# Second-block sums of the FFN up-projection (the T4 operand): moved from VectorE adds to accumulating Pool DMAs, with the sum counts and Pool queue order adjusted

A Trainium2 kernel in raw Bass, reviewed for correctness before it was run.

## The reference

~~~python
import jax, jax.numpy as jnp
from jax import lax
import numpy as np
import math
D_MODEL = 1024
BATCH = 1
SEQ = 256
DEPTH = 1
CHUNK = 64
MEM_LEN = 256
FOX_HEADS = 8
FOX_HEAD_DIM = 64
FOX_WIDTH = FOX_HEADS * FOX_HEAD_DIM
POOL_WIDTH = D_MODEL - FOX_WIDTH
POOL_WINDOWS = (2, 4, 8, 16)
POOL_GROUPS = len(POOL_WINDOWS)
POOL_GROUP_DIM = POOL_WIDTH // POOL_GROUPS
IN_COLS = 3 * FOX_WIDTH + POOL_WIDTH + FOX_HEADS
MEM_HEADS = 4
MEM_HEAD_DIM = 128
MEM_WIDTH = MEM_HEADS * MEM_HEAD_DIM
D_FF = ((-(-8 * D_MODEL // 3) + 255) // 256) * 256
Q_BLOCK = 128
EPS = 1e-6
def rmsnorm(x, g):
    xf = x.astype(jnp.float32)
    y = xf * lax.rsqrt(jnp.mean(xf * xf, axis=-1, keepdims=True) + EPS)
    return (y * g.astype(jnp.float32)).astype(x.dtype)
def forgetting_attention(q, k, v, f_logit):
    c = jnp.cumsum(jax.nn.log_sigmoid(f_logit.astype(jnp.float32)), axis=-1)
    scale = FOX_HEAD_DIM ** -0.5
    S = q.shape[2]
    outs = []
    for start in range(0, S, Q_BLOCK):
        end = start + Q_BLOCK
        qb = q[:, :, start:end]
        kb = k[:, :, :end]
        vb = v[:, :, :end]
        s = jnp.einsum('bhqd,bhkd->bhqk', qb, kb, preferred_element_type=jnp.float32) * scale
        s = s + c[:, :, start:end, None] - c[:, :, None, :end]
        qpos = start + jnp.arange(Q_BLOCK)
        kpos = jnp.arange(end)
        s = jnp.where(kpos[None, :] <= qpos[:, None], s, -jnp.inf)
        p = jax.nn.softmax(s, axis=-1)
        outs.append(jnp.einsum('bhqk,bhkd->bhqd', p.astype(vb.dtype), vb))
    return jnp.concatenate(outs, axis=2)
def multiscale_pool(p, w_pool, pool_scale):
    B, S, _ = p.shape
    pf = p.astype(jnp.float32).reshape(B, S, POOL_GROUPS, POOL_GROUP_DIM)
    cs = jnp.concatenate([jnp.zeros((B, 1, POOL_GROUPS, POOL_GROUP_DIM), jnp.float32),
                          jnp.cumsum(pf, axis=1)], axis=1)
    t = jnp.arange(S)
    outs = []
    for g, w in enumerate(POOL_WINDOWS):
        csg = cs[:, :, g]
        lower = jnp.pad(csg, ((0, 0), (w - 1, 0), (0, 0)))[:, :S]
        cnt = jnp.minimum(t + 1, w).astype(jnp.float32)[None, :, None]
        mixed = (csg[:, 1:] - lower) / cnt - pf[:, :, g]
        outs.append(jnp.einsum('bsc,cd->bsd', mixed, w_pool[g].astype(jnp.float32)))
    y = jnp.concatenate(outs, axis=-1) * pool_scale.astype(jnp.float32)
    return y.astype(p.dtype)
def head_split(t, n_heads, head_dim):
    B, S, _ = t.shape
    return t.reshape(B, S, n_heads, head_dim)
def first_inputs(seed: int = 0) -> dict:
    key = jax.random.key(seed)
    ks = jax.random.split(key, 24)
    f32 = jnp.float32
    D = D_MODEL
    def nrm(k, shape, fan_in):
        return jax.random.normal(k, shape, f32) * (fan_in ** -0.5)
    def gain(k, shape):
        return 1.0 + 0.05 * jax.random.normal(k, shape, f32)
    return {
        "x": jax.random.normal(ks[0], (BATCH, SEQ, D), f32),
        "mem": jax.random.normal(ks[1], (BATCH, MEM_LEN, D), f32),
        "g_mix": gain(ks[2], (DEPTH, D)),
        "w_in": nrm(ks[3], (DEPTH, D, IN_COLS), D),
        "b_forget": 3.0 + 0.5 * jax.random.normal(ks[4], (DEPTH, FOX_HEADS), f32),
        "g_q_fox": gain(ks[5], (DEPTH, FOX_HEAD_DIM)),
        "g_k_fox": gain(ks[6], (DEPTH, FOX_HEAD_DIM)),
        "w_pool": nrm(ks[7], (DEPTH, POOL_GROUPS, POOL_GROUP_DIM, POOL_GROUP_DIM), POOL_GROUP_DIM),
        "pool_scale": gain(ks[8], (DEPTH, POOL_WIDTH)),
        "w_out": nrm(ks[9], (DEPTH, D, D), D),
        "g_mem_q": gain(ks[10], (DEPTH, D)),
        "g_mem_kv": gain(ks[11], (DEPTH, D)),
        "w_mem_q": nrm(ks[12], (DEPTH, D, MEM_WIDTH), D),
        "w_mem_kv": nrm(ks[13], (DEPTH, D, 2 * MEM_WIDTH), D),
        "g_q_mem": gain(ks[14], (DEPTH, MEM_HEAD_DIM)),
        "g_k_mem": gain(ks[15], (DEPTH, MEM_HEAD_DIM)),
        "w_mem_out": nrm(ks[16], (DEPTH, MEM_WIDTH, D), MEM_WIDTH),
        "g_ffn": gain(ks[17], (DEPTH, D)),
        "w_gate_up": nrm(ks[18], (DEPTH, D, 2 * D_FF), D),
        "w_down": nrm(ks[19], (DEPTH, D_FF, D), D_FF),
    }
def first_block(x, mem, g_mix, w_in, b_forget, g_q_fox, g_k_fox, w_pool, pool_scale, w_out,
              g_mem_q, g_mem_kv, w_mem_q, w_mem_kv, g_q_mem, g_k_mem, w_mem_out,
              g_ffn, w_gate_up, w_down):
    B, S, _ = x.shape
    h = x
    for l in range(DEPTH):
        xn = rmsnorm(h, g_mix[l])
        z = jnp.einsum('bsd,dc->bsc', xn, w_in[l])
        q = z[..., :FOX_WIDTH]
        k = z[..., FOX_WIDTH:2 * FOX_WIDTH]
        v = z[..., 2 * FOX_WIDTH:3 * FOX_WIDTH]
        p_in = z[..., 3 * FOX_WIDTH:3 * FOX_WIDTH + POOL_WIDTH]
        f_logit = z[..., 3 * FOX_WIDTH + POOL_WIDTH:] + b_forget[l]
        q = rmsnorm(head_split(q, FOX_HEADS, FOX_HEAD_DIM), g_q_fox[l]).transpose(0, 2, 1, 3)
        k = rmsnorm(head_split(k, FOX_HEADS, FOX_HEAD_DIM), g_k_fox[l]).transpose(0, 2, 1, 3)
        v = head_split(v, FOX_HEADS, FOX_HEAD_DIM).transpose(0, 2, 1, 3)
        fox = forgetting_attention(q, k, v, f_logit.transpose(0, 2, 1))
        fox = fox.transpose(0, 2, 1, 3).reshape(B, S, FOX_WIDTH)
        pool = multiscale_pool(p_in, w_pool[l], pool_scale[l])
        h = h + jnp.einsum('bsc,cd->bsd', jnp.concatenate([fox, pool], axis=-1), w_out[l])
        hn = rmsnorm(h, g_mem_q[l])
        mn = rmsnorm(mem, g_mem_kv[l])
        mq = rmsnorm(head_split(jnp.einsum('bsd,dc->bsc', hn, w_mem_q[l]), MEM_HEADS, MEM_HEAD_DIM), g_q_mem[l])
        mkv = jnp.einsum('bmd,dc->bmc', mn, w_mem_kv[l])
        mk = rmsnorm(head_split(mkv[..., :MEM_WIDTH], MEM_HEADS, MEM_HEAD_DIM), g_k_mem[l])
        mv = head_split(mkv[..., MEM_WIDTH:], MEM_HEADS, MEM_HEAD_DIM)
        sc = jnp.einsum('bshd,bmhd->bhsm', mq, mk, preferred_element_type=jnp.float32) * (MEM_HEAD_DIM ** -0.5)
        pm = jax.nn.softmax(sc, axis=-1).astype(mv.dtype)
        mo = jnp.einsum('bhsm,bmhd->bshd', pm, mv).reshape(B, S, MEM_WIDTH)
        h = h + jnp.einsum('bsc,cd->bsd', mo, w_mem_out[l])
        hn = rmsnorm(h, g_ffn[l])
        gu = jnp.einsum('bsd,df->bsf', hn, w_gate_up[l])
        act = jax.nn.silu(gu[..., :D_FF]) * gu[..., D_FF:]
        h = h + jnp.einsum('bsf,fd->bsd', act, w_down[l])
    return h
DEPTH_2 = 2
N_A_LAYERS = DEPTH_2 // 2
N_B_LAYERS = DEPTH_2 - N_A_LAYERS
HEAD_DIM = 64
N_HEADS = D_MODEL // (2 * HEAD_DIM)
D_FF_2 = 2816
CONV_WIDTH = 3
NORM_EPS = 1e-6
def rmsnorm_2(x, g):
    xf = x.astype(jnp.float32)
    y = xf * lax.rsqrt(jnp.mean(xf * xf, axis=-1, keepdims=True) + NORM_EPS)
    return (y * g.astype(jnp.float32)).astype(x.dtype)
def swiglu(x, w_gu, w_down):
    gate, up = jnp.split(x @ w_gu, 2, axis=-1)
    return (jax.nn.silu(gate) * up) @ w_down
def short_gated_conv(xn, w_in, conv_k, w_out):
    b_gate, c_gate, z = jnp.split(xn @ w_in, 3, axis=-1)
    u = c_gate * z
    rhs = conv_k[:, None, :].astype(u.dtype)
    conv = lax.conv_general_dilated(
        u, rhs, window_strides=(1,), padding=[(CONV_WIDTH - 1, 0)],
        dimension_numbers=('NWC', 'WIO', 'NWC'), feature_group_count=u.shape[-1])
    return (b_gate * conv) @ w_out
def alibi_slopes(n_heads):
    return 2.0 ** (-8.0 * jnp.arange(1, n_heads + 1, dtype=jnp.float32) / n_heads)
def shared_kv(h, kv_norm_g, w_kv):
    Bsz, S, _ = h.shape
    k_flat, v_flat = jnp.split(rmsnorm_2(h, kv_norm_g) @ w_kv, 2, axis=-1)
    k = k_flat.reshape(Bsz, S, N_HEADS, 2, HEAD_DIM)
    v = v_flat.reshape(Bsz, S, N_HEADS, 2 * HEAD_DIM)
    return k, v
def diff_attention(xn, k, v, w_q, lam_params, subln_g, w_o, lambda_init):
    Bsz, S, _ = xn.shape
    q = (xn @ w_q).reshape(Bsz, S, N_HEADS, 2, HEAD_DIM)
    lp = lam_params.astype(jnp.float32)
    lam = jnp.exp(jnp.sum(lp[0] * lp[1])) - jnp.exp(jnp.sum(lp[2] * lp[3])) + lambda_init
    scale = HEAD_DIM ** -0.5
    n_blocks = S // Q_BLOCK
    q_blocks = q.reshape(Bsz, n_blocks, Q_BLOCK, N_HEADS, 2, HEAD_DIM).swapaxes(0, 1)
    slopes = alibi_slopes(N_HEADS)
    kpos = jnp.arange(S)
    def one_block(args):
        q_blk, start = args
        qpos = start + jnp.arange(Q_BLOCK)
        dist = (qpos[:, None] - kpos[None, :]).astype(jnp.float32)
        s = jnp.einsum('bqhcd,bkhcd->bhcqk', q_blk, k,
                       preferred_element_type=jnp.float32) * scale
        s = s - slopes[None, :, None, None, None] * dist
        s = jnp.where(dist >= 0, s, -jnp.inf)
        p = jax.nn.softmax(s, axis=-1)
        a = p[:, :, 0] - lam * p[:, :, 1]
        return jnp.einsum('bhqk,bkhe->bqhe', a, v)
    o = lax.map(one_block, (q_blocks, jnp.arange(n_blocks) * Q_BLOCK))
    o = o.swapaxes(0, 1).reshape(Bsz, S, N_HEADS, 2 * HEAD_DIM).astype(jnp.float32)
    o = o * lax.rsqrt(jnp.mean(o * o, axis=-1, keepdims=True) + NORM_EPS)
    o = o * subln_g.astype(jnp.float32) * (1.0 - lambda_init)
    return o.reshape(Bsz, S, N_HEADS * 2 * HEAD_DIM).astype(xn.dtype) @ w_o
def second_inputs(seed: int = 0) -> dict:
    key = jax.random.key(seed)
    ks = jax.random.split(key, 16)
    D = D_MODEL
    nrm = lambda k, shape, fan_in: jax.random.normal(k, shape, jnp.float32) * fan_in ** -0.5
    x = jax.random.normal(ks[0], (BATCH, SEQ, D), jnp.float32)
    ffn_w_gu = nrm(ks[1], (DEPTH_2, 2, D, 2 * D_FF_2), D)
    ffn_w_down = nrm(ks[2], (DEPTH_2, 2, D_FF_2, D), D_FF_2)
    norm_g = 1.0 + 0.05 * jax.random.normal(ks[3], (DEPTH_2, 6, D), jnp.float32)
    conv_w_in = nrm(ks[4], (N_A_LAYERS, D, 3 * D), D)
    conv_k = nrm(ks[5], (N_A_LAYERS, CONV_WIDTH, D), CONV_WIDTH)
    conv_w_out = nrm(ks[6], (N_A_LAYERS, D, D), D)
    kv_norm_g = 1.0 + 0.05 * jax.random.normal(ks[7], (D,), jnp.float32)
    w_kv = nrm(ks[8], (D, 2 * D), D)
    attn_w_q = nrm(ks[9], (N_B_LAYERS, D, D), D)
    attn_lambda = 0.1 * jax.random.normal(ks[10], (N_B_LAYERS, 4, HEAD_DIM), jnp.float32)
    attn_subln_g = 1.0 + 0.05 * jax.random.normal(ks[11], (N_B_LAYERS, 2 * HEAD_DIM), jnp.float32)
    attn_w_o = nrm(ks[12], (N_B_LAYERS, D, D), D)
    return {"x": x, "ffn_w_gu": ffn_w_gu, "ffn_w_down": ffn_w_down, "norm_g": norm_g,
            "conv_w_in": conv_w_in, "conv_k": conv_k, "conv_w_out": conv_w_out,
            "kv_norm_g": kv_norm_g, "w_kv": w_kv, "attn_w_q": attn_w_q,
            "attn_lambda": attn_lambda, "attn_subln_g": attn_subln_g, "attn_w_o": attn_w_o}
def second_block(x, ffn_w_gu, ffn_w_down, norm_g, conv_w_in, conv_k, conv_w_out,
              kv_norm_g, w_kv, attn_w_q, attn_lambda, attn_subln_g, attn_w_o):
    h = x
    k = v = None
    for l in range(DEPTH_2):
        g = norm_g[l]
        if l == N_A_LAYERS:
            k, v = shared_kv(h, kv_norm_g, w_kv)
        h = h + 0.5 * rmsnorm_2(swiglu(rmsnorm_2(h, g[0]), ffn_w_gu[l, 0], ffn_w_down[l, 0]), g[1])
        xn = rmsnorm_2(h, g[2])
        if l < N_A_LAYERS:
            mix = short_gated_conv(xn, conv_w_in[l], conv_k[l], conv_w_out[l])
        else:
            j = l - N_A_LAYERS
            lambda_init = 0.8 - 0.6 * math.exp(-0.3 * l)
            mix = diff_attention(xn, k, v, attn_w_q[j], attn_lambda[j],
                                 attn_subln_g[j], attn_w_o[j], lambda_init)
        h = h + rmsnorm_2(mix, g[3])
        h = h + 0.5 * rmsnorm_2(swiglu(rmsnorm_2(h, g[4]), ffn_w_gu[l, 1], ffn_w_down[l, 1]), g[5])
    return h
def setup_inputs(seed=0):
    out = dict(first_inputs(seed))
    for name, value in second_inputs(seed + 1).items():
        if name != "x":
            out[name + "_2"] = value
    return out
def reference(
    x, mem, g_mix, w_in, b_forget, g_q_fox, g_k_fox, w_pool, pool_scale, w_out, g_mem_q,
    g_mem_kv, w_mem_q, w_mem_kv, g_q_mem, g_k_mem, w_mem_out, g_ffn, w_gate_up, w_down,
    ffn_w_gu_2, ffn_w_down_2, norm_g_2, conv_w_in_2, conv_k_2, conv_w_out_2, kv_norm_g_2,
    w_kv_2, attn_w_q_2, attn_lambda_2, attn_subln_g_2, attn_w_o_2,
):
    x = first_block(
        x, mem, g_mix, w_in, b_forget, g_q_fox, g_k_fox, w_pool, pool_scale, w_out, g_mem_q,
        g_mem_kv, w_mem_q, w_mem_kv, g_q_mem, g_k_mem, w_mem_out, g_ffn, w_gate_up, w_down,
    )
    return second_block(
        x, ffn_w_gu_2, ffn_w_down_2, norm_g_2, conv_w_in_2, conv_k_2, conv_w_out_2, kv_norm_g_2,
        w_kv_2, attn_w_q_2, attn_lambda_2, attn_subln_g_2, attn_w_o_2,
    )
_drawn_inputs = setup_inputs
def setup_inputs(seed=0):
    import zlib
    import numpy as np
    out = dict(_drawn_inputs(seed))
    spreads = {}
    factors = {'g_q_fox': 3.135,
     'g_k_fox': 3.151,
     'g_mem_q': 6.713,
     'g_mem_kv': 4.337,
     'g_q_mem': 6.553,
     'g_k_mem': 6.325,
     'g_ffn': 5.26,
     'kv_norm_g_2': 28.392,
     'attn_subln_g_2': 39.512,
     'norm_g_2': 6.601,
     'attn_lambda_2': 8.0}
    for name, (base, spread) in spreads.items():
        noise = np.random.default_rng([zlib.crc32(name.encode()), seed]).standard_normal(out[name].shape)
        drawn = base * np.exp(spread * noise) if base else spread * noise
        out[name] = __import__('jax').numpy.asarray(drawn.astype(out[name].dtype))
    for name, factor in factors.items():
        out[name] = (out[name] * factor).astype(out[name].dtype)
    return out
~~~

## The kernel before

This version passed the check below.

Parts that the change does not touch are left out, as marked.

~~~python
import math
from contextlib import ExitStack
import numpy as np
import concourse.bass as bass
from concourse import mybir
F32 = mybir.dt.float32
F32R = mybir.dt.float32r
ALU = mybir.AluOpType
ACT = mybir.ActivationFunctionType
AX = mybir.AxisListType
P = 128
S = 256
TOKS = S // P
D = 1024
KD = D // P
HALF = 512
FOX_H, FOX_DH = 8, 64
MEM_H, MEM_DH = 4, 128
DIFF_H, DIFF_DH = 8, 64
FF = 2816
FJ = FF // 256
WINDOWS = (2, 4, 8, 16)
EPS = 1e-6
NEG = -1.0e37
RING = 3
UNIT = 2048
U_IN, U_MK, U_OUT, U_MV0, U_MQ, U_MV1, U_MO = 0, 8, 10, 14, 15, 17, 18
U_FFN = (20, 65, 126, 171, 232)
U_CIN, U_COUT = 110, 122
U_K, U_Q0, U_V0, U_Q1, U_V1, U_O = 216, 220, 222, 224, 226, 228
UNITS = 277
SQUARES = 4
GROUPS = SQUARES + 3
FFN_OPS = [("N0a", 0), ("N0b", 0), ("N1a", 0), ("N1b", 0)]
FFN_OPS += [(_n, 0) for _n in ("P1", "P2", "P5", "P6", "P3", "P7")] + [("D0", 0), ("P4", 0), ("D1", 0)]
for _p in range(1, SQUARES):
    FFN_OPS += [("P1", _p), ("P5", _p), ("P6", _p), ("P3", _p), ("P7", _p), ("Da", _p - 1), ("P2", _p), ("P4", _p),
                ("Db", _p - 1)]
FFN_OPS += [("N2a", 0), ("N2b", 0), ("Da", SQUARES - 1), ("Db", SQUARES - 1), ("DN2", 0)]
OP = {name: i for i, name in enumerate(FFN_OPS)}
FFN_UNITS = len(FFN_OPS)
SUMS = tuple((_p, _t) for _p in range(SQUARES) for _t in ("T1", "T2", "T4"))
ADDED_T4 = ()
def sums_ready(f, p, name):
    return len(SUMS) * f + SUMS.index((p, name)) + 1
def t4_added(f, p):
    return 32 * (len(ADDED_T4) * f + ADDED_T4.index(p) + 1)
def down_block(name, p):
    return {"D0": 0, "D1": 1, "Da": 2 * p + 2, "Db": 2 * p + 3, "DN2": FJ - 1}[name]
def is_second(d):
    return d % 2 == 1 and 3 <= d < FJ - 1
def is_product(u):
    return any(u0 <= u < u0 + FFN_UNITS and FFN_OPS[u - u0][0][0] == "P" for u0 in U_FFN)
LOADED = [u for u in range(UNITS) if not is_product(u)]
LOAD = {u: i for i, u in enumerate(LOADED)}
APART = (U_CIN + 1,) + tuple(u + 1 for u in U_FFN)
def home(u):
    return RING if u in APART else u % RING
XT_ORDER = [("x", 8), ("mq", 8), ("ffn0", 8), ("ffn1", 8), ("cin", 8),
            ("cout", 8), ("ffn2", 8), ("ffn3", 8), ("ffn4", 8)]
XT = {}
TD = {}
_x = _t = 0
for _n, _c in XT_ORDER:
    XT[_n], TD[_n] = _x, _t
    if _n == "cout":
        _x += _c
    else:
        _x += TOKS * _c
        _t += TOKS * _c // 2
CHUNKS = dict(XT_ORDER)
ST = {n: i for i, n in enumerate(["h0", "mem", "h1", "h2", "h3", "y0", "h4", "y1", "h5", "y2", "h6", "y3",
                                  "h7", "y4", "h8", "y5"])}
MEAN = {n: 4.0 if n in ("y0", "y2", "y3", "y5") else 1.0 for n in ST}
TOK1 = {n: i + 1 for i, n in enumerate(["ffn1", "cin", "ffn3", "q", "out"])}
H_UP = {n: i for i, n in enumerate(["mq", "ffn0", "ffn1", "cin", "ffn2", "ffn3", "q", "ffn4", "out"])}
def raw_slot(u):
    return LOAD[u] % RING
def h_ready(reader, t, half):
    return 4 * H_UP[reader] + 2 * t + half + 1
G_N2, G_CONV, G_ROWS1 = 0, 96, 120
G_MIX, G_MEMKV, G_MEMQ, G_FFN, G_KV, G_POOL, G_SUB, G_QF, G_KF, G_QM, G_KM = (
    120, 128, 136, 144, 152, 160, 164, 165, 166, 167, 168)
G_ROWS2 = 49
G_ONE = 169
def n2(layer, i):
    return G_N2 + (layer * 6 + i) * KD
def build(nc, a, out):
    lambda_init = 0.8 - 0.6 * math.exp(-0.3)
    SUB_M = 1.0 / (1.0 - lambda_init) ** 2
    slopes = [2.0 ** (-8.0 * (h + 1) / DIFF_H) for h in range(DIFF_H)]
    ctx = ExitStack()
    with ctx:
        def sb(name, shape, dt=F32):
            return ctx.enter_context(nc.sbuf_tensor(name, shape, dt))
        def sem(name):
            return ctx.enter_context(nc.semaphore(name))
        raw = [sb(f"w_raw{s}", [P, UNIT]) for s in range(RING)]
# ... lines 99 to 104 left out
        Z = sb("Z", [P, TOKS, 4 * HALF])
        QT = sb("QT", [P, 8, S])
        KT = sb("KT", [P, 8, S])
        VD = sb("VD", [P, TOKS, D])
# ... lines 109 to 130 left out
        CK = 64 + FOX_H
        SQ = tmp[:, :, :].rearrange("p t c -> p (t c)")
# ... lines 133 to 142 left out
        SS = sb("row_squares", [P, len(ST), TOKS, 2])
        SV = sb("row_var", [P, len(ST), TOKS])
        RS = sb("row_rstd", [P, len(ST), TOKS])
        HS = sb("head_squares", [P, 5, 16])
        HV = sb("head_var", [P, 5, 16])
        HR = sb("head_rstd", [P, 5, 16])
# ... lines 149 to 165 left out
        WB = {"B11": Z[:, 0, :], "B12": Z[:, 1, :], "B21": QT[:, :, :].rearrange("p c t -> p (c t)"),
              "B22": nat[:, :, :].rearrange("p t c -> p (t c)")}
        WT = {"T1": KT[:, :, :].rearrange("p c t -> p (c t)"), "T2": VD[:, :, :].rearrange("p t c -> p (t c)"),
              "T3": WB["B12"]}
        WT["T4"] = WT["T2"]
        OPERAND = {"P1": "B11", "P2": "B21", "P3": "B22", "P4": "T4", "P5": "T1", "P6": "T2", "P7": "T3"}
        uT = work[:, 1024:1024 + 4 * (S + 2)].rearrange("p (k t) -> p k t", k=4)
# ... lines 173 to 176 left out
        PAD = 8
# ... lines 178 to 189 left out
        B = [ctx.enter_context(nc.psum_tensor(f"B{i}", [P, HALF], F32)) for i in range(6)]
        T = [ctx.enter_context(nc.psum_tensor(f"T{i}", [P, HALF], F32)) for i in range(2)]
        PAIR = [(B[0], B[1]), (B[2], B[3]), (B[4], B[5])]
        TURN = [T[0], T[1], B[4], B[5]]
        TURN_LATE = [T[0], T[1], B[2], B[3]]
        TURN_MEM = [T[1], B[5], B[4], B[2]]
        def turn_banks(name):
            return {"ffn0": TURN_MEM, "ffn4": TURN_LATE}.get(name, TURN)
        GU = PAIR[2]
        ROUND = [(T[1], B[4], B[5]), (B[5], T[1], B[4]), (B[4], B[5], T[1])]
# ... lines 200 to 203 left out
        FILL = PAIR[1]
        OUTP = (PAIR[0], PAIR[1])
        MQB, MVB = PAIR[0], PAIR[1]
        MO0, MO1 = (B[2], B[3]), (B[0], B[1])
        MOP = ((MO0[0], MO1[0]), (MO0[1], MO1[1]))
        F0 = (B[3], B[0])
        AO = (PAIR[0], PAIR[2])
        w_loaded = [sem(f"w_loaded{s}") for s in range(RING)]
        w_hi, w_lo, w_used = sem("w_hi_written"), sem("w_lo_written"), sem("w_unit_used")
        b_in = {n: sem(f"block_{n}_in") for n in WB}
        t_ok = sem("weight_sums_ready")
        t3_in, t4_in = sem("block_B22_added_to_B12"), sem("block_B21_added_to_T2")
        sx_ok, sx_hi, sx_lo = sem("x_sums_ready"), sem("x_sums_hi_written"), sem("x_sums_lo_written")
# ... lines 217 to 265 left out
        q_t, q_hi, q_lo = sem("q_chunks_turned"), sem("q_T_hi_written"), sem("q_T_lo_written")
        ao_t, ao_hi, ao_lo = sem("head_pair_turned"), sem("head_pair_T_hi_written"), sem("head_pair_T_lo_written")
        qz_ok = sem("query_halves_zeroed")
        lam_ok = sem("lambda_ready")
        gate_ok, act_ok, act_t, act_hi, act_lo = (sem("gate_ready"), sem("act_ready"), sem("act_turned"),
                                                  sem("act_hi_written"), sem("act_lo_written"))
        conv_p, conv_t, conv_u, conv_c, conv_x = (sem("conv_product_ready"), sem("conv_turned"), sem("conv_u_out"),
                                                  sem("conv_taps_summed"), sem("conv_x_ready"))
        dve_step, pool_step = sem("dve_step"), sem("pool_step")
        out_done = sem("out_written")
        block = ctx.enter_context(nc.Block())
        M_S, M_X, M_E, M_R = FOX_H, 2 * FOX_H, 2 * FOX_H, FOX_H
        D_S, D_X, D_E, D_R = M_S + MEM_H, M_X + MEM_H, M_E + 2 * MEM_H, M_R + MEM_H
        HT_QF, HT_KF, HT_KM, HT_QM, HT_KD, HT_QD = 0, 1, 2, 3, 4, 6
        FEED_U, FEED_B = (1, 2, 5, 6), (3, 4, 7, 8)
        EV_IN, EV_MEMKV, EV_CIN, EV_K, EV_Q0, EV_V0, EV_Q1, EV_V1 = 0, 4, 6, 12, 14, 15, 16, 17
        EV_P = EV_IN + 3
        SLOTS = ((2, 3), (3, 2), (1, 1), (2, 1), (1, 1), (2, 1), (1, 1), (1, 3))
        HN_D = 5
        FILL_Q, FILL_V = ((3, 3), (3, 4)), ((2, 3), (3, 3), (2, 1), (2, 0))
        @block.sync
        def _(sp):
            def load(u, parts):
                if LOAD[u] >= RING:
                    before = LOADED[LOAD[u] - RING]
                    sp.wait_ge(*((w_lo, before - 1) if before > 1 else (w0_lo, 4 * before + 4)))
                for dst, src in parts:
                    sp.dma_start(dst, src).then_inc(w_loaded[raw_slot(u)], 16)
            def k_unit(u, w, k0, col):
                v = w.rearrange("(k p) f -> p k f", p=P)
                r = raw[raw_slot(u)][:, :].rearrange("p (k c) -> p k c", k=4)
                load(u, [(r[:, i:i + 2, :], v[:, k0 + i:k0 + i + 2, col:col + HALF]) for i in (0, 2)])
            def block_in(name, p, w_gu):
                gu = w_gu.rearrange("(k p) f -> p k f", p=P)
                k0, col = 4 * (name[1] == "2"), 512 + 512 * p + FF * (name[2] == "2")
                r = WB[name].rearrange("p (k c) -> p k c", k=4)
                for i in (0, 2):
                    sp.dma_start(r[:, i:i + 2, :], gu[:, k0 + i:k0 + i + 2, col:col + HALF]).then_inc(b_in[name], 16)
            def ffn(f, w_gu, w_dn, first_blocks=None, next_gu=None):
                u0 = U_FFN[f]
                gu = w_gu.rearrange("(k p) f -> p k f", p=P)
                def up(name):
                    u = u0 + OP[name, 0]
                    j = {"N0": 0, "N1": 1, "N2": FJ - 1}[name[:2]]
                    k0 = 4 * (name[-1] == "b")
                    r = raw[raw_slot(u)][:, :].rearrange("p (k c) -> p k c", k=4)
                    load(u, [(r[:, :, 0:256], gu[:, k0:k0 + 4, j * 256:j * 256 + 256]),
                             (r[:, :, 256:512], gu[:, k0:k0 + 4, j * 256 + FF:j * 256 + FF + 256])])
                def down(name, p=0):
                    u, d = u0 + OP[name, p], down_block(name, p)
                    rows = w_dn[d * 256:d * 256 + 256, :].rearrange("(k p) f -> p k f", p=P)
                    load(u, [(raw[raw_slot(u)][:, D * k:D * k + D], rows[:, k, :]) for k in range(2)])
                def next_block(name, reader, p):
                    if p + 1 < SQUARES or next_gu is not None:
                        sp.wait_ge(w_lo, u0 + OP[reader, p] - 1)
                        if name == "B21" and p == 0:
                            sp.wait_ge(t_ok, sums_ready(f, 0, "T4"))
                        block_in(name, (p + 1) % SQUARES, w_gu if p + 1 < SQUARES else next_gu)
                def first_block(name):
                    if first_blocks:
                        block_in(name, 0, w_gu)
                up("N0a")
                up("N0b")
                up("N1a")
                if f == 4:
                    for w in first_blocks:
                        sp.wait_ge(*w)
                    first_block("B11")
                up("N1b")
                if f in (0, 2):
                    for w in first_blocks:
                        sp.wait_ge(*w)
                    first_block("B11")
                first_block("B12")
                first_block("B21")
                first_block("B22")
                down("D0")
                down("D1")
                down("Da", 0)
                next_block("B11", "P1", 0)
                next_block("B22", "P3", 0)
                next_block("B21", "P2", 0)
                next_block("B12", "P7", 0)
                down("Db", 0)
                down("Da", 1)
                for p in range(1, SQUARES):
                    next_block("B11", "P1", p)
                    next_block("B22", "P3", p)
                    next_block("B12", "P7", p)
                    if p == 1:
                        down("Db", 1)
                        next_block("B21", "P2", p)
                        down("Da", 2)
                    elif p == 2:
                        down("Db", 2)
                        next_block("B21", "P2", p)
                        up("N2a")
                    else:
                        up("N2b")
                        next_block("B21", "P2", p)
                        down("Da", 3)
                        down("Db", 3)
                        down("DN2")
            def k_groups(u0, w, cols):
                for g, col in enumerate(cols):
                    k_unit(u0 + 2 * g, w, 0, col)
                    k_unit(u0 + 2 * g + 1, w, 4, col)
            w_in = a["w_in"][0].rearrange("(k p) f -> p k f", p=P)
            for n in range(4):
                if n == 0:
                    sp.dma_start(h[:, 0, :], a["x"][0, 0:P, :]).then_inc(in_x[0], 16)
                c = n % 2 * 2 * HALF
                sp.dma_start(raw[n // 2][:, c:c + 2 * HALF].rearrange("p (k c) -> p k c", k=2),
                             w_in[:, 2 * n:2 * n + 2, 0:HALF]).then_inc(in_w0[n], 16)
            sp.dma_start(h[:, 1, :], a["x"][0, P:2 * P, :]).then_inc(in_x[1], 16)
            k_unit(U_IN + 2, a["w_in"][0], 0, 512)
            k_unit(U_IN + 3, a["w_in"][0], 4, 512)
# ... lines 383 to 406 left out
            for t in range(TOKS):
                for half in range(2):
                    sp.wait_ge(h_up, h_ready("out", t, half))
                    sp.dma_start(out[0, t * P:t * P + P, half * HALF:half * HALF + HALF],
                                 h[:, t, half * HALF:half * HALF + HALF]).then_inc(out_done, 16)
            sp.wait_ge(out_done, 64)
        @block.gpsimd
        def _(pool):
            steps = [0]
            def link(ins):
                steps[0] += 1
                ins.then_inc(pool_step, 1)
                pool.wait_ge(pool_step, steps[0])
            for o, n in ((G_MEMKV, "g_mem_kv"), (G_MEMQ, "g_mem_q"), (G_FFN, "g_ffn")):
                pool.dma_start(grow2[o - G_ROWS1:o - G_ROWS1 + 8, :],
                               a[n][0].rearrange("(k c) -> k c", c=P)).then_inc(in_gain, 16)
            pool.dma_start(grow2[32:40, :], a["kv_norm_g_2"].rearrange("(k c) -> k c", c=P)).then_inc(in_gain, 16)
            pool.dma_start(grow2[40:44, :], a["pool_scale"][0].rearrange("(k c) -> k c", c=P)).then_inc(in_gain, 16)
            pool.dma_start(grow2[44:45, :], a["attn_subln_g_2"]).then_inc(in_gain, 16)
            for r, n in ((45, "g_q_fox"), (46, "g_k_fox")):
                for c in range(2):
                    pool.dma_start(grow2[r:r + 1, 64 * c:64 * c + 64], a[n]).then_inc(in_gain, 16)
            pool.dma_start(grow2[47:48, :], a["g_q_mem"]).then_inc(in_gain, 16)
            pool.dma_start(grow2[48:49, :], a["g_k_mem"]).then_inc(in_gain, 16)
            pool.dma_start(grow1[0:96, :], a["norm_g_2"].rearrange("l i (k c) -> (l i k) c", c=P)).then_inc(in_gain, 16)
            pool.dma_start(grow1[96:120, :], a["conv_k_2"].rearrange("l w (k c) -> (l w k) c", c=P))\
                .then_inc(in_gain, 16)
            pool.memset(logf[:, :, :], 0.0).then_inc(logf_0, 1)
            pool.memset(mhalf[:, :], -0.5).then_inc(pool_step, 1)
            steps[0] += 1
            pool.wait_ge(pool_step, steps[0])
            with nc.allow_non_contiguous_dma(reason="8 columns of w_in"):
                pool.dma_start(wf[:, :, :], a["w_in"][0].rearrange("(k p) f -> p k f", p=P)[:, :, 2048:2056])\
                    .then_inc(in_small, 16)
            pool.dma_start(bf[:, :], a["b_forget"][0].partition_broadcast(P)).then_inc(in_small, 16)
            pool.dma_start(lamp[:, :, :], a["attn_lambda_2"][0].partition_broadcast(P)).then_inc(in_small, 16)
            for z in (cT, ahi, alo):
                link(pool.memset(z[64:P, :].bitcast(F32), 0.0))
            pool.wait_ge(w_loaded[2], 32)
            for dst, name in ((tri, "c_tri"), (foxmask, "c_mask"), (sel, "c_sel"), (cnt16, "c_cnt")):
                full = (slice(None),) * len(dst.shape)
                pool.dma_start(dst[full], a[name][full]).then_inc(in_const, 16)
            pool.dma_start(wpool[:, :, :], a["w_pool"][0].rearrange("g c d -> c g d")).then_inc(in_wpool, 16)
            def add_block(name, f, p, w_gu):
                n = SQUARES * f + p
                gu = w_gu.rearrange("(k p) f -> p k f", p=P)
                col = 512 + 512 * p + (FF if name == "T3" else 0)
                r = WT[name].rearrange("p (k c) -> p k c", k=4)
                if name == "T3":
                    pool.wait_ge(t_ok, sums_ready(f, p, "T1"))
                else:
                    pool.wait_ge(w_lo, U_FFN[f] + OP["P6", p] - 1)
                for i in (0, 2):
                    pool.dma_start(r[:, i:i + 2, :], gu[:, 4 + i:6 + i, col:col + HALF], accum_op=ALU.add)\
                        .then_inc(t3_in if name == "T3" else t4_in, 16)
            def add_blocks(f, w_gu, p0=0):
                for p in range(p0, SQUARES):
                    add_block("T3", f, p, w_gu)
                    if p in ADDED_T4:
                        add_block("T4", f, p, w_gu)
            def post_gain(b, layer, i):
                pool.wait_ge(*((h_up, 4 * (3 + b - 1) + 4) if b else (py_done, 1)))
                pool.dma_start(gpost[:, :], a["norm_g_2"][layer, i].partition_broadcast(P)).then_inc(post_in, 16)
            def windows():
                pool.wait_ge(pt_out, 2)
                pool.wait_ge(pads_ok, 3)
                for g, w in enumerate(WINDOWS[:3]):
                    src = poolT[g]
                    for level in range(g + 1):
                        d = 1 << level
                        dst = win[level % 2]
                        link(pool.tensor_tensor(dst[:, PAD:PAD + S], src[:, PAD:PAD + S], src[:, PAD - d:PAD + S - d],
                                                ALU.add))
                        src = dst
                    link(pool.tensor_scalar(wmean, src[:, PAD:PAD + S], 1.0 / w, 0.0, ALU.mult, ALU.add))
                    link(pool.tensor_tensor(wmean[:, 0:16], src[:, PAD:PAD + 16], cnt16[:, g, :], ALU.mult))
                    pool.tensor_tensor(mixT[:, g, :], wmean, poolT[g][:, PAD:PAD + S], ALU.subtract)\
                        .then_inc(mixed_ok, 1)
                    pool.wait_ge(mixed_ok, g + 1)
            def rsqrt(dst, var, src, scale, eps, done):
                link(pool.tensor_scalar(var, src, scale, eps, ALU.mult, ALU.add))
                pool.tensor_tensor(dst, var, mhalf[:, 0:dst.shape[1]], ALU.pow).then_inc(done, 1)
            def row_stat(name):
                s = ST[name]
                for t in range(TOKS):
                    pool.wait_ge(ssq, 4 * s + 2 * t + 2)
                    v = SV[:, s, t:t + 1]
                    link(pool.tensor_scalar(v, SS[:, s, t, 0:1], SS[:, s, t, 1:2], MEAN[name] * EPS, ALU.add, ALU.add))
                    pool.tensor_tensor(RS[:, s, t:t + 1], v, mhalf[:, 0:1], ALU.pow).then_inc(rstd, 1)
            def head_stat(n, count, dh, m=1.0):
                pool.wait_ge(hn_sum, n + 1)
                rsqrt(HR[:, n, 0:count], HV[:, n, 0:count], HS[:, n, 0:count], m / dh, m * EPS, hn_r)
            row_stat("h0")
            pool.wait_ge(in_const, 64)
            for g in range(2):
                pool.tensor_copy(selr[g][0:CK], sel[:, 4 * g:4 * g + 4, :]).then_inc(sel_ok, 1)
            head_stat(0, TOKS * FOX_H, FOX_DH)
            head_stat(1, TOKS * FOX_H, FOX_DH)
            pool.wait_ge(ht, 2 * HT_KF + 2)
            pool.memset(pool_rows[:, :, :, 0:PAD], 0.0).then_inc(pads_ok, 1)
            windows()
            row_stat("mem")
            head_stat(2, TOKS * MEM_H, MEM_DH)
            row_stat("h1")
            for t in range(TOKS):
                c = slice(t * MEM_H, t * MEM_H + MEM_H)
                pool.wait_ge(hn_sum, 3 + t + 1)
                link(pool.tensor_scalar(HV[:, 3, c], HS[:, 3, c], 1.0 / MEM_DH, EPS, ALU.mult, ALU.add))
                link(pool.tensor_tensor(HV[:, 3, c], HV[:, 3, c], mhalf[:, 0:MEM_H], ALU.pow))
                pool.tensor_tensor(HR[:, 3, c], HV[:, 3, c], RS[:, ST["h1"], t:t + 1].to_broadcast([P, MEM_H]),
                                   ALU.mult).then_inc(hn_r, 1)
            row_stat("h2")
            post_gain(0, 0, 1)
            pool.dma_start(dist[:, :], a["c_dist"]).then_inc(in_dist, 16)
            add_blocks(0, a["w_gate_up"][0])
            add_block("T3", 1, 0, a["ffn_w_gu_2"][0, 0])
            row_stat("h3")
            add_blocks(1, a["ffn_w_gu_2"][0, 0], 1)
# ... lines 525 to 534 left out
            add_blocks(2, a["ffn_w_gu_2"][0, 1])
            add_block("T3", 3, 0, a["ffn_w_gu_2"][1, 0])
            row_stat("y2")
            post_gain(3, 1, 1)
# ... lines 539 to 558 left out
        def _(act):
# ... lines 560 to 593 left out
            def sum_squares(stat, reader, u_last, late_split=None, gain=0, pairs=PAIR, early=4):
                tok_squares(stat, lambda t, half: pairs[half][t][:, :], 0,
                            [sum_done(reader, u_last, 0, half) for half in range(2)])
                if late_split is not None:
                    split_at(*late_split)
                    turned_hi(reader, lambda k: gain + k, 0, 0, early)
# ... lines 600 to 802 left out
            def ffn(f, stat, reader, gain, k0=0, kv=False):
# ... lines 804 to 808 left out
                def block(name, p):
                    u, n = u0 + OP[name, p], SQUARES * f + p
                    src = OPERAND[name]
                    if src in WB:
                        act.wait_ge(b_in[src], 32 * (n + 1))
                    elif src == "T3":
                        act.wait_ge(t3_in, 32 * (n + 1))
                    elif src == "T4" and p in ADDED_T4:
                        act.wait_ge(t4_in, t4_added(f, p))
                    else:
                        act.wait_ge(t_ok, sums_ready(f, p, src))
                    hi_free(u)
                    act.activation(whi[home(u)][:, :], (WB[src] if src in WB else WT[src]), ACT.Copy).then_inc(w_hi, 1)
# ... lines 822 to 1053 left out
        def _(dve):
# ... lines 1055 to 1062 left out
            def split_at(*units):
                for u in units:
                    if u < UNITS:
                        lo_of(u, raw[raw_slot(u)][:, :])
            def weight_sum(name, f, p):
                n = SQUARES * f + p
                a_name, block_name = {"T1": ("B11", "B12"), "T2": ("T1", "B22"), "T4": ("T2", "B21")}[name]
                dve.wait_ge(b_in[block_name], 32 * (n + 1))
                if name == "T1":
                    dve.wait_ge(b_in["B11"], 32 * (n + 1))
                else:
                    dve.wait_ge(t_ok, sums_ready(f, p, a_name))
                src = WB[a_name] if name == "T1" else WT[a_name]
                dve.tensor_tensor(WT[name], src, WB[block_name], ALU.add).then_inc(t_ok, 1)
            def turned_lo(name, gain_cols, t, k0=0, k1=KD):
                for k in range(k0, min(k1, CHUNKS[name])):
# ... lines 1079 to 1368 left out
            h_update("ffn0", U_MO + 1, 1, MOP)
            weight_sum("T1", 0, 0)
            turned_lo("ffn0", lambda k: G_FFN + k, 1)
            split_at(22)
# ... lines 1373 to 1394 left out
            def ffn(f, stat, reader, gain, update=lambda t: None, late_split=None, kv=False):
                u0 = U_FFN[f]
                if f:
                    turned(reader, lambda k: gain + k, u0, update, late_split,
                           (lambda: None) if f % 2 else lambda: weight_sum("T1", f, 0))
                def weights(name, p=0):
                    u = u0 + OP[name, p]
                    lo_of(u, raw[raw_slot(u)][:, :])
                def block(name, p):
                    src = OPERAND[name]
                    lo_of(u0 + OP[name, p], WB[src] if src in WB else WT[src])
                def next_sum(name):
                    if f in (0, 2):
                        weight_sum(name, f + 1, 0)
                def act_of(g, pair, c0=0):
                    for t in range(TOKS):
                        dve.wait_ge(gate_ok, 2 * GROUPS * f + 2 * g + t + 1)
                        dve.scalar_tensor_tensor(out=actn[:, t, c0:c0 + 256], in0=pair[t][:, 256:512],
                                                 scalar=RS[:, ST[stat], t:t + 1], in1=gate[:, t, 0:256],
                                                 op0=ALU.mult, op1=ALU.mult).then_inc(act_ok, 1)
                def result(name, p):
                    m = 3 * (SQUARES * f + p)
                    x, y, z = square_banks(p)
                    dve.wait_ge(w_used, u0 + OP[{"C22": "P7", "C12": "P3", "C11": "P2"}[name], p] + 1)
                    dve.wait_ge(snap, m + 3)
                    if name == "C22":
                        ins = dve.tensor_tensor(p5, p5, x[:, :], ALU.subtract)
                    elif name == "C12":
                        ins = dve.tensor_tensor(q2, z[:, :], q2, ALU.subtract)
                    else:
                        ins = dve.tensor_tensor(q1, y[:, :], q1, ALU.add)
                    ins.then_inc(c_ok, 1)
                def square_act(p, t):
                    dve.wait_ge(gate_ok, 2 * GROUPS * f + 2 * (2 + p) + t + 1)
                    if t == 0:
                        dve.wait_ge(c_ok, 3 * (SQUARES * f + p) + 2)
                    dve.scalar_tensor_tensor(out=actn[:, t, :], in0=p5 if t else q2, scalar=RS[:, ST[stat], t:t + 1],
                                             in1=gate[:, t, :], op0=ALU.mult, op1=ALU.mult).then_inc(act_ok, 1)
                def act_out(d):
                    dve.wait_ge(act_hi, FJ * f + d + 1)
                    hi, lo = act_parts(d)
                    dve.tensor_tensor(lo[:, :], act_bank(d)[:, :], hi[:, :].bitcast(F32), ALU.subtract).then_inc(act_lo, 1)
                total = x_total(reader)
                weights("N1b")
                dve.wait_ge(rstd, 2 * ST[stat] + 2)
                act_of(0, PAIR[0] if f else F0)
                x_sums(total)
                block("P1", 0)
                dve.wait_ge(sx_hi, f + 1)
                dve.tensor_tensor(ylo[:, :, :], xsum, yhi[:, :, :].bitcast(F32), ALU.subtract).then_inc(sx_lo, 1)
                block("P2", 0)
                act_of(1, GU, 256)
                act_out(0)
                if f % 2 == 0:
                    weight_sum("T2", f, 0)
                block("P5", 0)
                block("P6", 0)
                block("P3", 0)
                weight_sum("T4", f, 0)
                block("P7", 0)
                weights("D0")
                block("P4", 0)
                result("C22", 0)
                weights("D1")
                result("C12", 0)
                weight_sum("T1", f, 1)
                act_out(1)
                result("C11", 0)
                for p in range(1, SQUARES):
                    block("P1", p)
                    weight_sum("T2", f, p)
                    block("P5", p)
                    square_act(p - 1, 0)
                    square_act(p - 1, 1)
                    block("P6", p)
                    if p not in ADDED_T4:
                        weight_sum("T4", f, p)
                    block("P3", p)
                    block("P7", p)
                    act_out(2 * p)
                    weights("Da", p - 1)
                    act_out(2 * p + 1)
                    block("P2", p)
                    result("C22", p)
                    block("P4", p)
                    result("C12", p)
                    if p + 1 < SQUARES:
                        weight_sum("T1", f, p + 1)
                    weights("Db", p - 1)
                    result("C11", p)
                weights("N2a")
                square_act(SQUARES - 1, 0)
                weights("N2b")
                square_act(SQUARES - 1, 1)
                next_sum("T1")
                weights("Da", SQUARES - 1)
                next_sum("T2")
                act_out(2 * SQUARES)
                act_out(2 * SQUARES + 1)
                weights("Db", SQUARES - 1)
                act_of(GROUPS - 1, GU)
                if kv:
                    kv_round_lo(0)
                weights("DN2")
                act_out(FJ - 1)
                if kv:
                    kv_round_lo(1)
                split_at(u0 + FFN_UNITS)
                if kv:
                    kv_round_lo(2)
                    kv_round_lo(3)
                split_at(u0 + FFN_UNITS + 1)
            ffn(0, "h2", "ffn0", G_FFN)
            ffn(1, "h3", "ffn1", n2(0, 0), lambda t: h_update("ffn1", U_FFN[0] + FFN_UNITS - 1, t))
            turned("cin", lambda k: n2(0, 2) + k, U_CIN, lambda t: post_update(0, "y0", "cin", t))
            def conv_evac(g):
                evac(EV_CIN + g, U_CIN + 2 * g + 1, conv_places[g][:, 1, :], PAIR[g % 3], "h4")
            def conv_taps(p):
                dve.wait_ge(conv_u, p + 1)
                for w in (1, 0):
                    for k in (2 * p, 2 * p + 1):
                        if w == 0 and k == 2 * p:
                            dve.wait_ge(dve_step, steps[0])
                        g = gains[:, G_CONV + 8 * w + k:G_CONV + 8 * w + k + 1]
                        ins = dve.scalar_tensor_tensor(out=convx[:, k, :], in0=uT[:, k % 4, w:w + S], scalar=g,
                                                       in1=convx[:, k, :], op0=ALU.mult, op1=ALU.add)
                    if w:
                        steps[0] += 1
                        ins.then_inc(dve_step, 1)
                ins.then_inc(conv_c, 1)
            def conv_gate(p):
                dve.wait_ge(conv_t, FEED_B[p])
# ... lines 1527 to 1596 left out
            def combine(i):
                p0, p1 = probs[2 * i % 4], probs[(2 * i + 1) % 4]
                l0, l1 = slice(4 * i, 4 * i + 2), slice(4 * i + 2, 4 * i + 4)
                dve.wait_ge(at_e, D_E + 4 * i + 4)
# ... lines 1601 to 1603 left out
                for t, c0, c1 in ((0, 0, 128), (1, 128, 384)):
                    dve.scalar_tensor_tensor(out=p0[:, c0:c1], in0=p1[:, c0:c1],
                                             scalar=linv[:, 4 * i + t:4 * i + t + 1], in1=p0[:, c0:c1],
                                             op0=ALU.mult, op1=ALU.add).then_inc(at_a, 1)
            def o_sum(p):
# ... lines 1609 to 1683 left out
        def _(pe):
# ... lines 1685 to 2060 left out
            def ffn(f, reader, waits, kv=False, turned=False, nxt=None):
# ... lines 2062 to 2071 left out
                def block(name, p):
# ... lines 2073 to 2080 left out
                    for k in range(k0, k0 + 4):
                        ins = product(bank, home(u), columns(k), k, t, first and k == k0, k == k0 + 3, hi, lo,
                                      not first)
                    ins.then_inc(w_used, 1)
                def down_part(d, u, t, half):
# ... lines 2086 to 2178 left out
            def conv_feed(p, is_b):
                if not is_b:
                    pe.wait_ge(conv_p, p // 2 + 1)
                    src = Z[:, :, 512:1024] if p < 2 else Z[:, :, 1536:2048]
# ... lines 2183 to 2390 left out
_INS = ["x", "mem", "g_mix", "w_in", "b_forget", "g_q_fox", "g_k_fox", "w_pool", "pool_scale", "w_out", "g_mem_q",
# ... lines 2392 to 2413 left out
def kernel(**inputs):
# ... lines 2415 to 2418 left out
    for name, value in [(n, inputs[n]) for n in _INS] + list(constants().items()):
        v = np.ascontiguousarray(value)
        arrays[f"in_{name}"] = v
        args[name] = nc.dram_tensor(f"in_{name}", v.shape, mybir.dt.from_np(v.dtype), kind="ExternalInput").ap()
    out = nc.dram_tensor("out_0", (1, S, D), F32, kind="ExternalOutput").ap()
# ... lines 2424 to 2427 left out
~~~

## The change

Each square of the seven-product FFN up-projection needs T4 = T2 + B21, which VectorE computed in place over T2. The change takes all twenty of these adds off VectorE. GpSimd now issues DMAs that accumulate B21 straight from DRAM into the T2 buffer once product P6 has consumed T2, the same method already used for T3. `SUMS` shrinks to T1 and T2, `ADDED_T4` names every square, and the B21 reload no longer waits on a VectorE sum.

~~~diff
--- before.py
+++ after.py
@@ -38,10 +38,10 @@
                 ("Db", _p - 1)]
 FFN_OPS += [("N2a", 0), ("N2b", 0), ("Da", SQUARES - 1), ("Db", SQUARES - 1), ("DN2", 0)]
 OP = {name: i for i, name in enumerate(FFN_OPS)}
 FFN_UNITS = len(FFN_OPS)
-SUMS = tuple((_p, _t) for _p in range(SQUARES) for _t in ("T1", "T2", "T4"))
-ADDED_T4 = ()
+SUMS = tuple((_p, _t) for _p in range(SQUARES) for _t in ("T1", "T2"))
+ADDED_T4 = (0, 1, 2, 3)
 def sums_ready(f, p, name):
     return len(SUMS) * f + SUMS.index((p, name)) + 1
 def t4_added(f, p):
     return 32 * (len(ADDED_T4) * f + ADDED_T4.index(p) + 1)
@@ -317,10 +317,8 @@
                     load(u, [(raw[raw_slot(u)][:, D * k:D * k + D], rows[:, k, :]) for k in range(2)])
                 def next_block(name, reader, p):
                     if p + 1 < SQUARES or next_gu is not None:
                         sp.wait_ge(w_lo, u0 + OP[reader, p] - 1)
-                        if name == "B21" and p == 0:
-                            sp.wait_ge(t_ok, sums_ready(f, 0, "T4"))
                         block_in(name, (p + 1) % SQUARES, w_gu if p + 1 < SQUARES else next_gu)
                 def first_block(name):
                     if first_blocks:
                         block_in(name, 0, w_gu)
@@ -459,12 +457,12 @@
                 for i in (0, 2):
                     pool.dma_start(r[:, i:i + 2, :], gu[:, 4 + i:6 + i, col:col + HALF], accum_op=ALU.add)\
                         .then_inc(t3_in if name == "T3" else t4_in, 16)
             def add_blocks(f, w_gu, p0=0):
-                for p in range(p0, SQUARES):
-                    add_block("T3", f, p, w_gu)
-                    if p in ADDED_T4:
-                        add_block("T4", f, p, w_gu)
+                for p in range(SQUARES):
+                    if p >= p0:
+                        add_block("T3", f, p, w_gu)
+                    add_block("T4", f, p, w_gu)
             def post_gain(b, layer, i):
                 pool.wait_ge(*((h_up, 4 * (3 + b - 1) + 4) if b else (py_done, 1)))
                 pool.dma_start(gpost[:, :], a["norm_g_2"][layer, i].partition_broadcast(P)).then_inc(post_in, 16)
             def windows():
@@ -1449,9 +1447,8 @@
                     weight_sum("T2", f, 0)
                 block("P5", 0)
                 block("P6", 0)
                 block("P3", 0)
-                weight_sum("T4", f, 0)
                 block("P7", 0)
                 weights("D0")
                 block("P4", 0)
                 result("C22", 0)
@@ -1466,10 +1463,8 @@
                     block("P5", p)
                     square_act(p - 1, 0)
                     square_act(p - 1, 1)
                     block("P6", p)
-                    if p not in ADDED_T4:
-                        weight_sum("T4", f, p)
                     block("P3", p)
                     block("P7", p)
                     act_out(2 * p)
                     weights("Da", p - 1)
~~~

## The check

The check is the build for the chip, then a run in the instruction-level simulator with its race detector on. The run must end, and the outputs must be finite and agree with the reference within bounds. The ways it can end:

A. it passes
B. a data race: two accesses to the same memory (SBUF, PSUM or DRAM) that nothing orders, a PSUM bank conflict among them
C. a semaphore race: a wait that different increments can meet, or an increment or clear that is not ordered with a wait and can change what the wait sees
D. deadlock or hang: instructions wait on each other for ever, whether the build finds the cycle, the simulator stops, or the run times out
E. NaN or inf turns up in an output or on the way
F. wrong values: finite, but they differ from the reference by more than the check allows
G. a read of memory that was never written or still holds another tile's data, or an access out of bounds
H. the build refuses the kernel: no space, an operand or instruction that the hardware rules do not allow, or a check of the builder such as low-precision accumulation
I. the chip stops the program with an error

## The review, before the run

**VD, the buffer of T2 and T4 (highest risk).** `WT["T4"] = WT["T2"]`, so the DMA read-modify-writes bytes that VectorE wrote and that ACT and VectorE read for P6.
- The DMA waits on `pool.wait_ge(w_lo, U_FFN[f] + OP["P6", p] - 1)`. `w_lo` starts at unit 2, so unit u is increment u-1. The SP reloads use the same `u0 + OP[reader, p] - 1`.
- ACT's P6 high part first waits `t_ok` for T2. VectorE's low part needs that high part, since it is the block minus its rounded half. Its `w_lo` therefore covers the T2 write and both T2 reads. With the VectorE T4 sum gone, P6 is T2's only reader.

**T4 read.** ACT's branch `elif src == "T4" and p in ADDED_T4` waits `t4_in >= 32*(4f + p + 1)`. VectorE reads T4 only after ACT's `w_hi`. The next T2 write follows the P4 low part in VectorE's order: `weight_sum("T2", f, p)` at the next p; after P4 of square 3, `next_sum("T2")` for f in (0, 2), or `weight_sum("T2", f, 0)` of the next FFN after f=1 and f=3.

**`t4_in` counts.** Each `add_block` issues two DMAs of 16, so 32 per square.
- The DMAs for p+1 wait for P6(p+1). Its high part on ACT comes after the P4(p) wait, so later increments cannot satisfy an earlier wait.
- Five FFNs of four squares end at 640.

**`add_blocks` with p0=1.** For f=1, `add_block("T3", 1, 0, ...)` is issued early. The new loop still visits p=0 and issues T4(1,0) before T3(1,1). If T4(1,0) were skipped, P4(1,0) would hang; it is not skipped. The f=3 call is among the omitted lines, and its early T3(3,0) is visible in the same form.

**`t_ok` counts.** `SUMS` has 8 entries per FFN, ordered T1(p), T2(p).
- VectorE issues T1(0), T2(0), T1(1), T2(1) and so on up to T2(3).
- For f in (0, 2), `next_sum` then issues T1 and T2 of f+1. The matching sums inside f=1 and f=3 are skipped by the `f % 2` tests.
- `sums_ready` is recomputed from the tuple, so ACT and Pool waits follow. All visible references to `(…, "T4")` in `sums_ready` are removed or lie in dead branches.

**B21 reload.** The removed `sp.wait_ge(t_ok, sums_ready(f, 0, "T4"))` protected VectorE's read of B21 after P2(0). That reader no longer exists. P2's low part covers the remaining ACT and VectorE reads. The DMA takes its addend from DRAM, not from QT.

**Deadlock.** The Pool queue runs T3(p), T4(p), T3(p+1).
- T4(p) waits P6(p). P6(p) precedes P7(p), and P7's T3(p) is already issued.
- T3(p+1) waits T1(p+1), which VectorE issues after P4(p). T4(p) is already queued ahead of it.
- At p≥1 the old VectorE T4 also followed `square_act(p - 1, …)` and P6, so ACT's P4 gains no new VectorE dependency. At p=0 the dependency is weaker than before.
- After T4(f,3), Pool's later statistics are for the FFN output or the next stage. P6(f,3) needs none of them.
- For f=1, `row_stat("h3")` precedes T4(1,0). P6(1,0) already needs that result.

**Arithmetic and layout.** B21 is rows 4 to 7 of the k blocks, column `512 + 512*p`, without FF. `add_block` uses `4 + i:6 + i` and adds FF only for T3. VD flattens to 2048 columns, seen as 4×512, the same shape as T3's target. Source and destination are both fp32. The sum is still (T1+B22)+B21. The two DMAs write disjoint halves, so no accumulate overlaps another. Accumulation is issued from GpSimd, where the Trainium skill's "DMA: Bandwidth & Descriptors" page requires it.

**Reuse of VD by attention.** In FFN 3 the T4 DMA has landed before P4(3,3) is split, so later V evacuations see no DMA in flight. No PSUM bank is touched.

**Least trusted place.** The Pool queue around the early T3 of FFN 1 and 3, because part of that order is not shown. The earlier T3 waits already constrain it: T3(3,1) could not be reached unless the statistics came first.

A 91%, B 3%, C 1%, D 3%, E 0.3%, F 1%, G 0.3%, H 0.3%, I 0.1%.

Forecast: A.

## The result

The version passed the check. It also gave the right result on a Trainium2 chip.

## An earlier try

An earlier version of this change deadlocked:

~~~text
DeadlockException: Deadlock detected!
simulate(): machine quiescent with 6 timeline(s) still parked — deadlock:
  core 0 I-1758: parked on SemWait { wait: SyncWait { sync_type: semaphore, id: 112, ant_name: Some("block_B21_added_to_T2"), wait_mode: sem_ge_imm, wait_value: Some(160), wait_reg: None }, receive_overhead_ns: 4 }
  core 0 I-256: parked on SemWait { wait: SyncWait { sync_type: semaphore, id: 104, ant_name: Some("w_lo_written"), wait_mode: sem_ge_imm, wait_value: Some(76), wait_reg: None }, receive_overhead_ns: 0 }
  core 0 I-3771: parked on SemWait { wait: SyncWait { sync_type: semaphore, id: 103, ant_name: Some("w_hi_written"), wait_mode: sem_ge_imm, wait_value: Some(75), wait_reg: None }, receive_overhead_ns: 7 }
  core 0 I-3773: parked on DeviceAcquire { device: Engine { engine: DVE, component: WAIT_STAGE }, role: OTHER, parts: DeviceParts { mask: 65535, mode: 0 } }
  core 0 I-7262: parked on SemWait { wait: SyncWait { sync_type: semaphore, id: 117, ant_name: Some("block_results_ready"), wait_mode: sem_ge_imm, wait_value: Some(13), wait_reg: None }, receive_overhead_ns: 12 }
[cut]
~~~

From that version to this one:

~~~diff
--- before.py
+++ after.py
@@ -452,22 +452,22 @@
                 r = WT[name].rearrange("p (k c) -> p k c", k=4)
                 if name == "T3":
                     pool.wait_ge(t_ok, sums_ready(f, p, "T1"))
                 else:
                     pool.wait_ge(w_lo, U_FFN[f] + OP["P6", p] - 1)
                 for i in (0, 2):
                     pool.dma_start(r[:, i:i + 2, :], gu[:, 4 + i:6 + i, col:col + HALF], accum_op=ALU.add)\
                         .then_inc(t3_in if name == "T3" else t4_in, 16)
             def add_blocks(f, w_gu, p0=0):
-                for p in range(p0, SQUARES):
-                    add_block("T3", f, p, w_gu)
-                    if p in ADDED_T4:
-                        add_block("T4", f, p, w_gu)
+                for p in range(SQUARES):
+                    if p >= p0:
+                        add_block("T3", f, p, w_gu)
+                    add_block("T4", f, p, w_gu)
             def post_gain(b, layer, i):
                 pool.wait_ge(*((h_up, 4 * (3 + b - 1) + 4) if b else (py_done, 1)))
                 pool.dma_start(gpost[:, :], a["norm_g_2"][layer, i].partition_broadcast(P)).then_inc(post_in, 16)
             def windows():
                 pool.wait_ge(pt_out, 2)
                 pool.wait_ge(pads_ok, 3)
                 for g, w in enumerate(WINDOWS[:3]):
                     src = poolT[g]
                     for level in range(g + 1):
~~~

## Which parts matter

Each of these was run through the same check:

- the change without its part at lines 42 to 43 (from `SUMS = tuple((_p, _t) for _p in range(SQUARES) for _t in ("T1", "T2", `) of the kernel before: deadlocked ("DeadlockException: Deadlock detected! / simulate(): machine quiescent with 6 timeline(s) still parked — deadlock: /   core 0 I-1504: parked on SemWait { wait: SyncWait { sync_type: semaphore, id: 110, ant_name: Some("weight_sums_ready"), wait_mode: sem_ge_imm, wait_value: Some(3), wait_reg: None }, receive_overhead_ns: 4 }")
- the change without its part at lines 321 to 322 (from `if name == "B21" and p == 0:`) of the kernel before: was refused by the build ("ValueError: tuple.index(x): x not in tuple /   line 392, in _: ffn(0, a["w_gate_up"][0], a["w_down"][0], [(mo_t, 2)], a["ffn_w_gu_2"][0, 0]) /   line 347, in ffn: next_block("B21", "P2", 0)")
- the change without its part at lines 463 to 466 (from `for p in range(p0, SQUARES):`) of the kernel before: deadlocked ("DeadlockException: Deadlock detected! / simulate(): machine quiescent with 6 timeline(s) still parked — deadlock: /   core 0 I-1758: parked on SemWait { wait: SyncWait { sync_type: semaphore, id: 112, ant_name: Some("block_B21_added_to_T2"), wait_mode: sem_ge_imm, wait_value: Some(160), wait_reg: None }, receive_overhead_ns: 4 }")

## Why

**The count of T4 additions decides it.** P4 of FFN f, square p, is gated on ACT by `act.wait_ge(t4_in, t4_added(f, p))`, which needs 32·(4f + p + 1). `add_block` issues two DMAs of 16 each, so every square must be added exactly once, in order, over all five FFNs.

FFN 1 calls `add_blocks(1, a["ffn_w_gu_2"][0, 0], 1)` because T3(1,0) is issued early, before `row_stat("h3")`. The new loop runs `for p in range(SQUARES):` and applies `if p >= p0:` to T3 only, so T4(1,0) is still issued.

The earlier try used `for p in range(p0, SQUARES):`, which skipped it. FFN 0 supplies 4·32 = 128, and P4(1,0) needs 32·5 = 160. The parked wait on `block_B21_added_to_T2` shows 160.

In code order, Pool runs `add_blocks(0, …)`, T3(1,0), `row_stat("h3")`, then T3(1,1), which needs T1(1,1). VectorE issues T1(1,1) after `block("P4", 0)`. That block needs ACT's high part of P4(1,0), which follows the 160 wait. No instruction supplies the missing 32 ahead of that wait.

The other parked values fit. Unit 65 + 11 = 76 is P4(1,0), and numbered u − 1 it is 75, the `w_hi_written` wait. Unit 77 is D1, and the `w_lo_written` wait is 76. `block_results_ready` at 13 is C22 of FFN 1, square 0. Running the change without its `add_blocks` part gave the same wait of 160.

**The sum count.** `SUMS` must list what VectorE really issues: T1 and T2, eight per FFN. Without the `SUMS`/`ADDED_T4` part the run deadlocked with `weight_sums_ready` at 3.

With the old tuple, 3 is `sums_ready(0, 0, "T4")`. VectorE has issued T1(0,0) and T2(0,0), which is 2. Its next sum, T1(0,1), stands after `block("P4", 0)`, and that block waits for ACT's P4, which is itself waiting for 3.

**The removed SP wait.** `sp.wait_ge(t_ok, sums_ready(f, 0, "T4"))` had to go with the tuple entry. Leaving it in made the build stop with `ValueError: tuple.index(x): x not in tuple`. It had guarded VectorE's read of B21 for T4. The DMA takes its addend from DRAM, so only P2's readers remain, and the `w_lo` wait on P2 covers them.

**The in-place buffer.** T4 shares VD with T2. The DMA waits `pool.wait_ge(w_lo, U_FFN[f] + OP["P6", p] - 1)`. P6's low part reads T2 and subtracts the high part, so it comes after T2's write and ACT's read. P4's high part then waits for both DMAs, and its low part follows. The next T2 write is later still on VectorE. Naming an earlier product there would let the addition overwrite T2 under P6 (not run).

**No early satisfaction of `t4_in`.** T4(p+1) waits for P6(p+1)'s low part, and VectorE issues that after `block("P4", p)`. Increments for square p+1 therefore cannot fill P4(p)'s wait.

**The removed VectorE sums.** For p ≥ 1 the removed lines were dead once `ADDED_T4` names every square. Leaving the p = 0 call would issue a second addition of B21, which nothing orders against the DMA, and put an extra increment on `t_ok` (not run).

**Not settled.** FFN 3's `add_blocks` call is left out above; the pass implies that its T4(3,0) is issued. No run left out the two VectorE hunks, and none weakened the P6 wait.

## On a chip

The chip run shown gave the right result, but one right run does not prove the order of an accumulating DMA. The Trainium skill's "DMA: Bandwidth & Descriptors" page says such a DMA reads its destination and writes it later with nothing holding the bytes, so safety rests on the P6 `w_lo` wait before it and the full `t4_in` count after it, both in the code. Whether the change saves time is not shown.

## The review in hindsight

The forecast of A was right, and the deciding step was the count under "`add_blocks` with p0=1": "If T4(1,0) were skipped, P4(1,0) would hang; it is not skipped." That is how the earlier try failed, at the wait of 160 that the review's own formula gives for f=1, p=0.

The review also saw that the waits computed from `SUMS` follow the tuple, and that the removed SP wait lost its reader. The leave-one-out runs bear out the first; for the second they show that the wait could not be built with the new tuple, and the pass with the race detector on fits the claim about the reader.

One step was left implicit. The claim that VectorE's low part needs ACT's high part rests on `lo_of`, which is left out above. The parked `w_hi_written` wait of 75, next to an instruction parked at the DVE wait stage, later supports it. The review noted that FFN 3's call is among the omitted lines and did not treat its form as proved.

## What to carry to other kernels

When work moves from one engine to a queue that already has a special case, such as a first item issued early, check that the new work does not inherit the skip. Compute the first wait after the special case and count the increments that reach it: 128 against 160 here.
When an event leaves a shared counter, change the list of events, every wait computed from it and the instruction that raised it together. Here one piece left behind gave a deadlock and another a build error.
Before an accumulating DMA, find a wait that covers every earlier reader and writer of its destination, order the next reader and the next writer behind the full count, and check that no later increment can fill that count.
